# A change to a kernel

A Trainium2 kernel in raw Bass. Each change is traced through the code before it is run; then its result is given, and at the end why.

## The inputs

From the reference program:

~~~python
D_MODEL = 1024
BATCH = 1
SEQ = 1024
DEPTH = 1
DEC_BATCH = 8
DEC_SEQ = 1
PAST_LEN = 2048
PAGE_SIZE = 128
HEAD_DIM = 64
ATTN_WIDTH = D_MODEL // 2
N_HEADS = ATTN_WIDTH // HEAD_DIM
N_KV_HEADS = 2
Q_PER_KV = N_HEADS // N_KV_HEADS
KV_WIDTH = N_KV_HEADS * HEAD_DIM
WINDOW = 128
ROPE_THETA = 10000.0
LRU_WIDTH = D_MODEL - ATTN_WIDTH
LRU_HEADS = 8
LRU_BLOCK = LRU_WIDTH // LRU_HEADS
CONV_WIDTH = 4
LRU_C = 8.0
IN_WIDTH = ATTN_WIDTH + 2 * KV_WIDTH + 2 * LRU_WIDTH
SPLITS = [ATTN_WIDTH, ATTN_WIDTH + KV_WIDTH, ATTN_WIDTH + 2 * KV_WIDTH, ATTN_WIDTH + 2 * KV_WIDTH + LRU_WIDTH]
N_GROUPS = 4
EXPERTS_PER_GROUP = 8
TOP_K = 2
D_EXPERT = D_MODEL // 4
EPS = 1e-6
NEG_INF = -1e30
kernel_name = "hymba_rglru_swa_sink_hmoe_step"
~~~

The reference program's inputs, by name, type and shape:

~~~text
x_prompt: float32 [1, 1024, 1024]
x_sample: float32 [8, 1, 1024]
cache_k_win: float32 [1, 8, 128, 2, 64]
cache_v_win: float32 [1, 8, 128, 2, 64]
state_conv: float32 [1, 8, 3, 512]
state_lru_h: float32 [1, 8, 512]
ln1_g: float32 [1, 1024]
w_in: float32 [1, 1024, 1792]
w_conv: float32 [1, 4, 512]
b_conv: float32 [1, 512]
w_rg_a: float32 [1, 8, 64, 64]
b_rg_a: float32 [1, 512]
w_rg_x: float32 [1, 8, 64, 64]
b_rg_x: float32 [1, 512]
lru_lambda: float32 [1, 512]
attn_sinks: float32 [1, 8]
gn_attn: float32 [1, 512]
gn_lru: float32 [1, 512]
w_out: float32 [1, 1024, 1024]
ln2_g: float32 [1, 1024]
w_router_grp: float32 [1, 1024, 4]
b_router_grp: float32 [1, 4]
w_router_exp: float32 [1, 1024, 32]
b_router_exp: float32 [1, 32]
w_exp_gate: float32 [1, 4, 8, 1024, 256]
w_exp_up: float32 [1, 4, 8, 1024, 256]
w_exp_down: float32 [1, 4, 8, 256, 1024]
final_g: float32 [1024]
~~~

## The kernel

This version passes the check below. Parts that the changes do not touch are left out, as marked.

~~~python
from contextlib import ExitStack
import numpy as np
import concourse.bass as bass
from concourse import mybir
F32 = mybir.dt.float32
BF16 = mybir.dt.bfloat16
I32 = mybir.dt.int32
U32 = mybir.dt.uint32
ALU = mybir.AluOpType
ACT = mybir.ActivationFunctionType
AX_X = mybir.AxisListType.X
ds = bass.ds
P = 128
D_MODEL = 1024
KD = D_MODEL // P
SEQ = 1024
NDEC = 8
TOKENS = SEQ + NDEC
NPT = SEQ // P
NT = NPT + 1
TURN = [NPT] + list(range(NPT))
DO = D_MODEL // 4
HEAD_DIM = 64
N_HEADS = 8
N_KV = 2
WINDOW = 128
ATTN = N_HEADS * HEAD_DIM
KV = N_KV * HEAD_DIM
QKV = ATTN + 2 * KV
DQ = QKV // 4
LRU = D_MODEL - ATTN
NFT = LRU // P
CONV = 4
# ... lines 34 to 39 stand in the diff
N_PER_GROUP = 8
NE = N_GROUPS * N_PER_GROUP
NR = N_GROUPS + NE
D_EXPERT = D_MODEL // 4
KF = D_EXPERT // P
TOPK = 2
CAP = P
SLOTS = 96
STRIP = 32
PER_E = SLOTS // STRIP
PER_R = P // STRIP
NU = NE * SLOTS // P
MAXC = -(-(TOKENS - SLOTS) // CAP)
NCOL = NU + NE * MAXC
NQ = P // STRIP
CHUNK_D = D_MODEL // NQ
NSTRIP = PER_R * NU
MAXV = TOPK * TOKENS // (SLOTS + 1) + 1
NG = 6
ND = 7
NX = 3
XCUT = [0, P, 2 * P, 4 * P, 6 * P, TOKENS]
XPART = [0, 1, 2, 2, 3, 3, 4, 4, 4]
NEXT_X = [(), (2,), (3,), (4,), (5,), (6,), (7, 8), (), ()]
NO = 3
HALF = D_MODEL // 2
GUW = KD * 2 * D_EXPERT
F_G, F_D = (NE - NG) % NG, (NE - ND) % ND
DNW = KF * D_MODEL
EPS = 1e-6
MASKED = -1e30
NOROW = 1 << 20
GELU_C = 0.7978845608028654
GELU_A = 0.044715
C_W, C_B, C_BA, C_BX, C_LAM, C_GN, C_ST, C_H0 = 0, 4, 5, 6, 7, 8, 9, 33
C_N = 41
O_XS, O_HS, O_XL, O_HL, O_N = 0, 8, 16, 19, 20
K_ID, K_UP, K_MASK, K_LOW, K_CS, K_THR, K_IE, K_IV, K_VALID = 0, 128, 256, 768, 896, 1472, 1480, 1512, 1536
K_Q = 1536 + NT
K_N = K_Q + 1
class Count:
    def __init__(self):
        self.base, self.n = 0, 0
    def up(self):
        self.n += 1
        return 1
    def now(self):
        return self.base + self.n
    def at(self, base):
        self.base, self.n = base, 0
def build(nc, a):
    xtab = nc.dram_tensor("xtab", (TOKENS, D_MODEL), F32).ap()
    ypair = nc.dram_tensor("ypair", (TOPK * TOKENS, D_MODEL), F32).ap()
    rowlist = nc.dram_tensor("rowlist", (CAP * NCOL, 2), I32).ap()
    toklist = nc.dram_tensor("toklist", (STRIP * PER_R * NCOL, 1), I32).ap()
    x2d = nc.dram_tensor("x2d", (TOKENS, D_MODEL), F32).ap()
    vnew = nc.dram_tensor("vnew", (NDEC, KV), F32).ap()
    with ExitStack() as ctx:
        def sb(name, shape, dt=F32):
            return ctx.enter_context(nc.sbuf_tensor(name, shape, dt))
        def sem(name):
            return ctx.enter_context(nc.semaphore(name))
        class Region:
            def __init__(self, t):
                self.t, self.words, self.at = t, t.shape[-1], 0
            def cut(self, *shape):
                n = int(np.prod(shape))
                v = self.t[:, self.at:self.at + n]
                self.at += n
                assert self.at <= self.words, (self.at, self.words)
                if len(shape) == 2:
                    v = v.rearrange("p (a b) -> p a b", a=shape[0])
                if len(shape) == 3:
                    v = v.rearrange("p (a b c) -> p a b c", a=shape[0], b=shape[1])
                return v
            def phase(self, at=0):
                self.at = at
# ... lines 117 to 125 left out
        chp = sb("chp", [P, NFT, C_N])
        drv = sb("drv", [P, NFT, 4])
# ... lines 128 to 137 left out
        rot = sb("rot", [P, 2, ATTN + KV])
        smo = sb("smo", [P, NFT, O_N])
        ident = cst[:, K_ID:K_ID + P]
        upper = cst[:, K_UP:K_UP + P]
        lower = cst[:, K_LOW:K_LOW + P]
        vd = sb("vd", [P, 2, KV])
        n_e, n_c, n_b = 2 * GUW + DNW, KD * D_MODEL, KD * NT * P
        n_a = n_e + n_c + n_b
        big = sb("BIG", [P, n_a + KD * NT * P])
        RA = Region(big[:, n_a:])
        xT_all = RA.cut(KD, NT * P)
        RA.phase()
        x2_all = RA.cut(NT, D_MODEL)
        xr = [xin[:, 0, :], xin[:, 1, :], x2_all[:, 0, :]]
        RB = Region(big[:, n_e + n_c:n_a])
        mT_all = RB.cut(KD, NT * P)
        RB.phase(NFT * NT * P)
        PT = RB.cut(4, 512)
        turned = RB.cut(2 * (ATTN + KV))
        t1 = turned[:, 0:ATTN + KV]
        t2 = turned[:, ATTN + KV:]
        dg = turned[:, 0:NT * P]
        sqa = RB.cut(2, 4, P)
        RC = Region(big[:, n_e:n_e + n_c])
        wqkv = RC.cut(KD, QKV)
        wxy1 = RC.cut(KD, 2 * P)
        RC.phase()
        wout = RC.cut(KD, D_MODEL)
        KQ = KD * QKV // D_MODEL
        wgu = [big[:, i * GUW:(i + 1) * GUW] for i in range(2)]
        wgu += [big[:, n_e + i * GUW:n_e + (i + 1) * GUW] for i in range(2)]
        wgu += [big[:, n_a + D_MODEL + i * GUW:n_a + D_MODEL + (i + 1) * GUW] for i in range(2)]
        wdn = [big[:, 2 * GUW:n_e]]
        wdn += [big[:, n_e + n_c + i * DNW:n_e + n_c + (i + 1) * DNW] for i in range(4)]
        wdn += [xin.rearrange("p a b -> p (a b)"), big[:, n_a - D_MODEL:n_a + D_MODEL]]
        RE = Region(big[:, 0:n_e])
        wxy0 = RE.cut(KD, 2 * P)
        wgate = RE.cut(2, 2 * P)
        v_all = RE.cut(NT + 1, KV)
        kT_all = RE.cut((NT + 1) * P)
        rbc = RE.cut(NT * P)
# ... lines 179 to 186 stand in the diff
        E = RD.cut(4, 512)
        qT = RD.cut(4, P)
        u_sb = RD.cut(ATTN + KV)
        rs = RD.cut(N_HEADS)
        mx = RD.cut(N_HEADS)
        nm = RD.cut(N_HEADS)
        dsink = RD.cut(N_HEADS)
        es = RD.cut(N_HEADS)
        den = RD.cut(N_HEADS)
        rinv = RD.cut(N_HEADS)
        RD.phase()
        xlb = RD.cut(CONV - 1 + TOKENS)
        cT = RD.cut(TOKENS)
        yb = RD.cut(TOKENS)
        inn = RD.cut(TOKENS)
        trs = xlb[:, CONV - 1:]
        tib = RD.cut(TOKENS)
        wv = RD.cut(TOKENS)
        sqh = RD.cut(TOKENS)
        sqacc = RD.cut(TOKENS)
        sqb = inn
        sm8 = RD.cut(4, 8)
        sa_mx = RD.cut(8)
        sa_es = RD.cut(8)
        sa_sum = RD.cut(8)
        saS = xin[:, 0, :]
        saP = xin[:, 1, 0:NDEC * N_HEADS]
        saT = xin[:, 1, P:P + NFT * NDEC].rearrange("q (a b) -> q a b", a=NFT)
        RD.phase()
        xn = RD.cut(2, D_MODEL)
        xT2 = RD.cut(KD, P)
        g2b = RD.cut(D_MODEL)
        x2t = RD.cut(512)
        lg = RD.cut(8)
        le = RD.cut(NE)
        top = RD.cut(8)
        eg = RD.cut(4)
        ohg = RD.cut(4)
        lem = RD.cut(N_PER_GROUP, N_GROUPS)
        les = RD.cut(8)
        toe = RD.cut(8)
# ... lines 228 to 250 left out
        RE.phase()
        yp5 = RE.cut(NT - 4, TOPK * D_MODEL)
# ... lines 253 to 281 left out
        x_rstd = sem("x_rstd")
        xT_in4 = sem("xT_in4")
        xs_ok = sem("xs_ok")
        s_ps = sem("s_ps")
        nmax_ok = sem("nmax_ok")
        exp_ok = sem("exp_ok")
        es_ok = sem("es_ok")
        qkv_ps = sem("qkv_ps")
        u_ok = sem("u_ok")
        v_ok = sem("v_ok")
        pt_ps = sem("pt_ps")
        pta_ok = sem("pta_ok")
        ptd_ok = sem("ptd_ok")
        o_ps = sem("o_ps")
        rot_ok = sem("rot_ok")
        qkT_ps = sem("qkT_ps")
        qT_ok = sem("qT_ok")
        en_ok = sem("en_ok")
        vd_ok = sem("vd_ok")
        kT_ok = sem("kT_ok")
        attn_ok = sem("attn_ok")
        sqa_ok = sem("sqa_ok")
        asq_ok = sem("asq_ok")
        drv_ok = sem("drv_ok")
        expl_ok = sem("expl_ok")
        diag_ok = sem("diag_ok")
        rbc_ps = sem("rbc_ps")
        rbc_ok = sem("rbc_ok")
        xl_ps = sem("xl_ps")
        yg_ps = sem("yg_ps")
        gt_ps = sem("gt_ps")
        xl_ok = sem("xl_ok")
        conv_ok = sem("conv_ok")
        y_ok = sem("y_ok")
        gate_ok = sem("gate_ok")
        s_ok = sem("s_ok")
        a_ok = sem("a_ok")
        y2_ok = sem("y2_ok")
        inn_ok = sem("inn_ok")
        th_ok = sem("th_ok")
        sqrt_ok = sem("sqrt_ok")
# ... lines 323 to 329 stand in the diff
        sa_q = sem("sa_q")
        sa_s = sem("sa_s")
        sa_e = sem("sa_e")
        sa_n = sem("sa_n")
        sa_pt = sem("sa_pt")
        sa_pte = sem("sa_pte")
        sa_pv = sem("sa_pv")
        sa_m = sem("sa_m")
        sa_sq = sem("sa_sq")
        ss_ps = sem("ss_ps")
        varal_ok = sem("varal_ok")
        ral_ok = sem("ral_ok")
        smo_out = sem("smo_out")
        kwin_out = sem("kwin_out")
        kv_dec = sem("kv_dec")
        wout_in = [sem("wout_in0"), sem("wout_in1")]
        op_ps = sem("op_ps")
        x2_ok = sem("x2_ok")
        ss2_ok = sem("ss2_ok")
        var2_ok = sem("var2_ok")
        rs2_ok = sem("rs2_ok")
        xn_ok = sem("xn_ok")
        xT2_ps = sem("xT2_ps")
        xT2a_ok = sem("xT2a_ok")
        xT2d_ok = ptd_ok
        XT2D_OK = 2 * NPT
        r_ps = sem("r_ps")
        lgx_ok = sem("lgx_ok")
        ege_ok = sem("ege_ok")
        top_ok = sem("top_ok")
        eexp_ok = sem("eexp_ok")
        M_ok = sem("M_ok")
        rk_ps = sem("rk_ps")
        idx_ok = sem("idx_ok")
        dec_ok = sem("dec_ok")
        lists_init = sem("lists_init")
        lists_in = sem("lists_in")
        tscat = [sem("tscat0"), sem("tscat1")]
        tl_in = sem("tl_in")
        cnt_ok = sem("cnt_ok")
        vtab_ok = sem("vtab_ok")
# ... lines 371 to 391 left out
        dve_done = sem("dve_done")
# ... lines 393 to 433 left out
        def trig(t, at):
            return cst[:, K_CS + 64 * t + at:K_CS + 64 * t + at + 32].rearrange("q (o c) -> q o c", o=1)\
# ... lines 436 to 439 left out
        def _(sp):
            def load_x(t, p, rows, sems):
                sp.dma_start(xin[0:rows, p, :], a["x"][ds(t * P, rows), :]).then_inc(sems[p], 16)
# ... lines 443 to 454 left out
            sp.dma_start(chp[:, :, :], a["chp"]).then_inc(sinks_in, 16)
# ... lines 456 to 474 left out
            sp.dma_start(a["s_c"], a["conv_old"][:, 1:CONV - 1, :]).then_inc(kv_dec, 16)
# ... lines 476 to 504 left out
            def load_x2(i):
                t = TURN[i]
                rows = P if t < NPT else NDEC
                sp.dma_start(xr[i % NX][0:rows], a["x"][ds(t * P, rows), :]).then_inc(x_in2[i % NX], 16)
            for i in range(NX):
                load_x2(i)
            sp.wait_ge(lru_ok, NFT + 1)
            sp.dma_start(a["rec"], smo[:, :, :]).then_inc(smo_out, 16)
# ... lines 513 to 572 left out
            assert gone == NE - 1
# ... lines 574 to 577 left out
            def load_more(at):
                e = sp.value_load(vtab[0:1, at], min_val=0, max_val=NE - 1)
                sp.dma_start(wgu[F_G], a["wexp"][ds(e, 1), :, 0:GUW].rearrange("o p n -> (o p) n")).then_inc(gu_in[F_G], 16)
                sp.dma_start(wdn[F_D], a["wexp"][ds(e, 1), :, GUW:].rearrange("o p n -> (o p) n")).then_inc(dn_in[F_D], 16)
# ... lines 582 to 584 left out
            sp.dma_start(x2_all[:, 0:NPT, :], x2d[0:SEQ, :].rearrange("(t p) d -> p t d", p=P)).then_inc(x2_in, 16)
            sp.dma_start(x2_all[0:NDEC, NPT, :], x2d[SEQ:TOKENS, :]).then_inc(x2_in, 16)
            with sp.If(nv > 1):
                with sp.Fori(1, nv) as v:
                    sp.wait_ge(gu_ps, v + NU)
                    sp.wait_ge(y_ps, 2 * v + 2 * NU)
                    load_more(ds(v, 1))
# ... lines 592 to 614 left out
        def _(pool):
# ... lines 616 to 621 left out
            pool.memset(mT_all[:, 0:NFT, SEQ:], 0.0).then_inc(mem0, 1)
# ... lines 623 to 654 left out
            def gelu_poly(f):
# ... lines 656 to 659 left out
                nc.gpsimd.tensor_tensor(inn, inn, yb, ALU.mult).then_inc(inn_ok, 1)
            with pool.Fori(0, NFT - 1) as f:
                gelu_poly(f)
                pool.wait_ge(sqb_ok, f + 2)
                nc.gpsimd.tensor_tensor(sqacc, sqacc, sqb, ALU.add).then_inc(pool_done, 1)
# ... lines 665 to 696 left out
            def gather(n):
# ... lines 698 to 701 left out
                for j in range(PER_R):
                    pool.indirect_dma_start(xg[:, p3, j * CHUNK_D:(j + 1) * CHUNK_D], None,
                                            xtab.rearrange("t (q e) -> (t q) e", q=NQ),
                                            bass.IndirectOffsetOnAxis(pid[:, PER_R * n + j:PER_R * n + j + 1].bitcast(U32), 0),
                                            bounds_check=NQ * TOKENS - 1, oob_is_err=False).then_inc(xg_in[p3], 16)
            def gather_rows(v, col):
                nc.gpsimd.tensor_copy(pidg[:, 0, :], lists[:, ds(col, 1), 0]).then_inc(pidg_ok, 1)
                pool.wait_ge(pidg_ok, v + 1)
                alone(pool)
                pool.indirect_dma_start(xg[:, 0, :], None, xtab,
                                        bass.IndirectOffsetOnAxis(pidg[:, 0, :].bitcast(U32), 0),
                                        bounds_check=TOKENS - 1, oob_is_err=False).then_inc(xg_in[0], 16)
            def spread(u, col):
# ... lines 715 to 717 left out
                nc.gpsimd.tensor_copy(pids[:, p2, :], lists[:, ds(col, 1), 1]).then_inc(pids_ok, 1)
# ... lines 719 to 722 left out
                pool.indirect_dma_start(ypair, bass.IndirectOffsetOnAxis(pids[:, p2, :].bitcast(U32), 0),
                                        yo[:, p2, :], None,
                                        bounds_check=TOPK * TOKENS - 1, oob_is_err=False).then_inc(yo_out[p2], 16)
# ... lines 726 to 741 left out
            with pool.If(nv > 1):
# ... lines 743 to 745 left out
                with pool.Fori(1, nv) as v:
                    col = pool.value_load(vtab[0:1, ds(v + MAXV + 1, 1)], min_val=0, max_val=NCOL - 1)
                    pool.wait_ge(xgT_ps, 2 * v + 2)
                    gather_rows(v + 1, col)
                    col = pool.value_load(vtab[0:1, ds(v + MAXV, 1)], min_val=0, max_val=NCOL - 1)
# ... lines 751 to 758 left out
            with pool.Fori(0, NT) as t:
                pool.wait_ge(var3_ok, t + 1)
                root(rs3[:, ds(t, 1)], ss3[:, ds(t, 1)], rs3_ok)
        @block.scalar
        def _(act):
            A = nc.scalar.activation
            for first_pass in (gate_ok, s_ok, sqb_ok, ss2_ok, ss3_ok, yoa_ok):
                act.sem_inc(first_pass, 1)
            def scale_x(c):
                act.wait_ge(xT_in[c], 16)
                for k in range(KD):
                    xk = xT_all[:, k, XCUT[c]:XCUT[c + 1]]
                    o = A(xk, xk, ACT.Copy, scale=g1[:, k:k + 1])
# ... lines 772 to 779 left out
            def evict_qkv(t):
# ... lines 781 to 784 left out
                if t < NPT:
                    A(u_sb[:, 0:ATTN], PS[:, 0, :], ACT.Copy, scale=rsx[:, t:t + 1])
                    A(u_sb[:, ATTN:], PS[:, 1, 0:KV], ACT.Copy, scale=rsx[:, t:t + 1]).then_inc(u_ok, 1)
                    A(v_all[:, t + 1, :], PS[:, 1, KV:2 * KV], ACT.Copy, scale=rsx[:, t:t + 1]).then_inc(v_ok, 1)
                    return
                r8 = rsx[0:NDEC, t:t + 1]
                for j in range(3):
                    A(u_sb[0:NDEC, j * DQ:(j + 1) * DQ], PS[32 * j:32 * j + NDEC, 0, 0:DQ], ACT.Copy, scale=r8)
                A(u_sb[0:NDEC, 3 * DQ:], PS[96:96 + NDEC, 0, 0:ATTN + KV - 3 * DQ], ACT.Copy, scale=r8).then_inc(u_ok, 1)
                A(v_all[0:NDEC, t + 1, :], PS[96:96 + NDEC, 0, ATTN + KV - 3 * DQ:DQ], ACT.Copy, scale=r8).then_inc(v_ok, 1)
# ... lines 795 to 797 left out
            def square_x(t):
                act.wait_ge(x_in[t % 2], 16 * (t // 2 + 1))
                if t >= 1:
                    act.wait_ge(x_sq, t)
                A(junk[:, :], xin[:, t % 2, :], ACT.Square, accum_out=ssx[:, t:t + 1]).then_inc(x_sq, 1)
            def evict_q(t):
                act.wait_ge(qkT_ps, 2 * t + 1)
                A(qT.rearrange("q a c -> q (a c)"), PS[:, q_bank(t), :], ACT.Copy, scale=HEAD_DIM ** -0.5).then_inc(qT_ok, 1)
            scale_x(0)
            square_x(0)
            act.wait_ge(expl_ok, 1)
            A(drv[:, :, 0], drv[:, :, 0], ACT.Exp, scale=-1.0).then_inc(drv_ok, 1)
            scale_x(1)
            square_x(1)
            evict_qkv(0)
            scale_x(2)
            evict_q(0)
            evict_qkv(1)
            for t in range(1, NT):
                b = t - 1
                softmax(b)
                if t == NT - 2:
                    evict_qkv(NT - 1)
                for n in NEXT_X[t]:
                    square_x(n)
                if t in (2, 4):
                    scale_x(2 + t // 2)
                for lo in range(2):
                    act.wait_ge(pt_ps, 2 * b + 1 + lo)
                    A(PT[:, lo, :], PS[:, SBANK[2 * lo], :], ACT.Copy).then_inc(pta_ok, 1)
                evict_q(t)
                if t < NT - 2:
                    evict_qkv(t + 1)
                act.wait_ge(o_ps, b + 1)
                if b >= 2:
                    act.wait_ge(asq_ok, b - 1)
                A(sqa[:, b % 2].rearrange("q a c -> q (a c)"), PS[:, 6, :], ACT.Square).then_inc(sqa_ok, 1)
            act.wait_ge(par_in, 16 * 8)
            act.wait_ge(sa_s, 1 + 8 + 1)
            A(saS[0:8, :], saS[0:8, :], ACT.Exp)
            A(sa_es[0:8, :], sa_mx[0:8, :], ACT.Exp, bias=sinkc[:, :], scale=-1.0).then_inc(sa_e, 1)
            act.wait_ge(sa_m, 2)
            A(saP[:, 0:NFT * NDEC], saT.rearrange("q a b -> q (a b)"), ACT.Square).then_inc(sa_sq, 1)
            for k in range(KD):
# ... lines 842 to 869 stand in the diff
            act.wait_ge(ral_ok, 1)
            for j in range(4):
                o = A(decA[:, j * DO:(j + 1) * DO], PS[32 * j:32 * j + NDEC, 4, 0:DO], ACT.Copy, scale=ral[0:NDEC, NPT:NT])
            o.then_inc(dec_ok, 1)
            act.wait_ge(op_ps, 2)
            act.wait_ge(ral_ok, 2)
            for j in range(4):
                o = A(decL[:, j * DO:(j + 1) * DO], PS[32 * j:32 * j + NDEC, 5, 0:DO], ACT.Copy, scale=rll[0:NDEC, NPT:NT])
            o.then_inc(dec_ok, 1)
            for i in range(NT):
                t = TURN[i]
                rows = P if t < NPT else NDEC
                def square_x2():
                    act.wait_ge(x2_ok, 2 * i + 2)
                    act.wait_ge(ss2_ok, i + 1)
                    A(junk[0:rows, :], xr[i % NX][0:rows], ACT.Square, accum_out=ss2[0:rows, t:t + 1]).then_inc(ss2_ok, 1)
                def evict_x2(half):
                    act.wait_ge(xT2_ps, 2 * i + half + 1)
                    if t == NPT:
                        act.wait_ge(xT2_ps, 2)
                        src = PS[:, 7, 32 * half:32 * half + 32]
                    else:
                        src = PS[:, t_bank(i, half), :]
                    A(xT2[:, 4 * half:4 * half + 4, 0:rows], src.rearrange("q (a c) -> q a c", a=4), ACT.Copy).then_inc(xT2a_ok, 1)
                if i < NT - 1:
                    square_x2()
                if i >= 1:
                    act.wait_ge(r_ps, i)
                evict_x2(0)
                if i < NT - 1:
                    evict_x2(1)
                else:
                    square_x2()
                act.wait_ge(lgx_ok, i + 1)
                A(eg, lg[:, 0:4], ACT.Exp, bias=sc[:, 0:1], accum_out=sc[:, 1:2]).then_inc(ege_ok, 1)
                act.wait_ge(top_ok, i + 1)
                A(sc[:, 3:4], toe[:, 1:2], ACT.Exp, bias=sc[:, 2:3]).then_inc(eexp_ok, 1)
            last = TURN[NT - 1]
            act.wait_ge(xn_ok, NT)
            act.dma_start(xtab[last * P:(last + 1) * P, :], xn[:, (NT - 1) % 2, :]).then_inc(xt_out[(NT - 1) % 2], 16)
            act.dma_start(x2d[last * P:(last + 1) * P, :], xr[(NT - 1) % NX]).then_inc(x2_out[(NT - 1) % NX], 16)
# ... lines 911 to 919 left out
            def unit_th(u):
                n, p2, p3, r2, r3 = u
                act.wait_ge(gu_ps, n + 1)
                A(hh[:, p2, :], PS[:, 2 + p2, 0:D_EXPERT], ACT.Tanh, scale=0.5).then_inc(th2_ok, 1)
# ... lines 924 to 949 left out
            with act.If(nv > 1):
                with act.Fori(1, nv) as v:
# ... lines 952 to 956 left out
            for t in range(NT):
# ... lines 958 to 960 left out
                A(junk[0:rows, 0:HALF], PS[0:rows, t % 4, :], ACT.Square, accum_out=ss3[0:rows, t:t + 1]).then_inc(ss3_ok, 1)
                act.wait_ge(x3_ok, t + 1)
                A(junk[0:rows, HALF:], x2_all[0:rows, t, HALF:], ACT.Square, accum_out=ss3b[0:rows, t:t + 1]).then_inc(ss3_ok, 1)
        @block.vector
        def _(dve):
            V = nc.vector
            for first_pass in (lru_ok, xl_ok, y_ok, yod_ok):
# ... lines 968 to 1006 left out
            def gain(b):
                dve.wait_ge(sqa_ok, b + 1)
                V.tensor_tensor(mT_all[:, 0:NFT, b * P:(b + 1) * P], PS[:, 6, :].rearrange("q (a c) -> q a c", a=NFT),
# ... lines 1010 to 1026 left out
            lam = chp[:, :, C_LAM]
            e_, z_, q_ = drv[:, :, 0], drv[:, :, 1], drv[:, :, 2]
# ... lines 1029 to 1053 left out
            V.tensor_scalar(drv[:, :, 0], chp[:, :, C_BA], 0.5, None, ALU.mult).then_inc(dve_done, dq.up())
            V.tensor_scalar(drv[:, :, 1], chp[:, :, C_BX], 0.5, None, ALU.mult).then_inc(dve_done, dq.up())
            dve.wait_ge(dve_done, dq.now())
            V.tensor_scalar(drv[:, :, 3], q_, -2.0, None, ALU.mult).then_inc(dve_done, dq.up())
# ... lines 1058 to 1084 left out
            dve.wait_ge(kT_ok, NT)
            for lo in range(2):
                half = slice(64 * lo, 64 * lo + 64)
                V.tensor_copy(Qs[half, :, lo::2], qT[half, :, 0:NDEC].rearrange("q k b -> q b k"))
            V.tensor_copy(kTs[:, :, 0], kT_all[:, P + SEQ:P + SEQ + NDEC]).then_inc(sa_q, 1)
            gain(NPT - 1)
            dve.wait_ge(rbc_ps, 1)
            V.tensor_copy(rbc[:, 0:1024].rearrange("q (a c) -> q a c", a=2), PS[:, 3:5, :])
            V.tensor_copy(rbc[:, 1024:1024 + P], PS[:, 5, 0:P]).then_inc(rbc_ok, 1)
            dve.wait_ge(rbc_ok, 1)
            dve.wait_ge(asq_ok, NPT)
            dve.wait_ge(qkT_ps, 2 * NT)
            V.memset(xlb[:, 0:CONV - 1], 0.0).then_inc(dve_done, dq.up())
            dve.wait_ge(dve_done, dq.now())
            dve.wait_ge(sa_s, 8)
            V.tensor_copy(saS[0:8, :].rearrange("q (a c) -> q a c", a=2), PS[0:8, 6:8, :]).then_inc(dve_done, dq.up())
            dve.wait_ge(dve_done, dq.now())
            s3 = saS[0:8, :].rearrange("q (b c) -> q b c", b=NDEC)
            V.reduce_max(sa_mx[0:8, :], s3, AX_X).then_inc(dve_done, dq.up())
            dve.wait_ge(dve_done, dq.now())
            V.tensor_scalar(sa_mx[0:8, :], sa_mx[0:8, :], sinkc[:, :], None, ALU.max).then_inc(sa_s, 1)
            dve.wait_ge(sa_s, 9)
            def bc8(ap):
                return ap.rearrange("q (m o) -> q m o", o=1).to_broadcast([8, NDEC, P])
            V.tensor_tensor(s3, s3, bc8(sa_mx[0:8, :]), ALU.subtract).then_inc(sa_s, 1)
            dve.wait_ge(sa_e, 1)
            V.reduce_sum(sa_sum[0:8, :], s3, AX_X).then_inc(dve_done, dq.up())
            dve.wait_ge(dve_done, dq.now())
            V.tensor_tensor(sa_sum[0:8, :], sa_sum[0:8, :], sa_es[0:8, :], ALU.add).then_inc(dve_done, dq.up())
            dve.wait_ge(dve_done, dq.now())
            V.reciprocal(sa_sum[0:8, :], sa_sum[0:8, :]).then_inc(dve_done, dq.up())
            dve.wait_ge(dve_done, dq.now())
            V.tensor_tensor(s3, s3, bc8(sa_sum[0:8, :]), ALU.mult).then_inc(sa_n, 1)
            dve.wait_ge(sa_pt, NDEC)
            V.tensor_copy(saP, PS[:, 6, 0:NDEC * N_HEADS]).then_inc(sa_pte, 1)
            dve.wait_ge(sa_pv, NDEC)
            for lo in range(2):
                half = slice(64 * lo, 64 * lo + 64)
                V.tensor_copy(saT[half], PS[half, 7, 0:64].rearrange("q (b t two) -> q t b two", two=2, b=NDEC)[:, :, :, lo]).then_inc(dve_done, dq.up())
            dve.wait_ge(dve_done, dq.now())
            for lo in range(2):
                half = slice(64 * lo, 64 * lo + 64)
# ... lines 1127 to 1142 stand in the diff
                                    rbc[:, c * CHUNK:(c + 1) * CHUNK], ALU.mult).then_inc(xl_ok, 1)
                dve.wait_ge(xl_ok, 3 * f + 4)
                for j in range(CONV):
                    wj = cp[:, C_W + j:C_W + j + 1]
                    dst, src = cT[:, 0:SEQ], xlb[:, j:j + SEQ]
                    dds = cT[:, SEQ:TOKENS]
                    srs = cp[:, C_ST + 8 * j:C_ST + 8 * j + 8] if j < CONV - 1 else xlb[:, CONV - 1 + SEQ:CONV - 1 + TOKENS]
# ... lines 1150 to 1169 stand in the diff
                dve.wait_ge(a_ok, f + 1)
                V.scalar_tensor_tensor(tib, wv, 1.0, tib, ALU.add, ALU.mult).then_inc(dve_done, dq.up())
                dve.wait_ge(dve_done, dq.now())
                dve.wait_ge(sqrt_ok, f + 1)
# ... lines 1174 to 1194 stand in the diff
                .then_inc(varal_ok, 1)
            V.memset(cnt, 0.0).then_inc(dve_done, dq.up())
            V.memset(lg, -3e38).then_inc(dve_done, dq.up())
            dve.wait_ge(dve_done, dq.now())
            decA, decL = xn[0:NDEC, 1, :], xn[0:NDEC, 0, :]
            dve.wait_ge(dec_ok, 1)
            dve.wait_ge(x_in2[0], 16)
            V.tensor_tensor(decA, decA, xr[0][0:NDEC], ALU.add).then_inc(dve_done, dq.up())
            dve.wait_ge(ss_ps, 2)
            V.tensor_scalar(vll[:, 0:NPT], PS[:, 7, 256:256 + NPT], 1.0 / LRU, EPS, ALU.mult, ALU.add)
            V.tensor_scalar(vll[0:NDEC, NPT:NT], PS[0:NDEC, 7, 256 + NPT:256 + NT], 1.0 / LRU, EPS, ALU.mult, ALU.add)\
                .then_inc(varal_ok, 1)
            dve.wait_ge(dve_done, dq.now())
            dve.wait_ge(dec_ok, 2)
            for n in range(2):
                cols = slice(512 * n, 512 * n + 512)
                V.tensor_tensor(xr[0][0:NDEC, cols], decA[:, cols], decL[:, cols], ALU.add).then_inc(x2_ok, 1)
            dve.wait_ge(ral_ok, 2)
            def x2_half(i, n):
                t, x = TURN[i], xr[i % NX]
                cols = slice(512 * n, 512 * n + 512)
                dve.wait_ge(x_in2[i % NX], 16 * (i // NX + 1) + X_IN2[i % NX])
                dve.wait_ge(op_ps, 2 * i + n + 1)
                dve.wait_ge(x2_ok, 2 * i + n)
                V.scalar_tensor_tensor(x2t, PS[:, a_bank(i, n), :], ral[:, t:t + 1], x[:, cols], ALU.mult, ALU.add)\
                    .then_inc(dve_done, dq.up())
                dve.wait_ge(dve_done, dq.now())
                V.scalar_tensor_tensor(x[:, cols], PS[:, 2 * n + 1, :], rll[:, t:t + 1], x2t, ALU.mult, ALU.add)\
                    .then_inc(x2_ok, 1)
            def variance2(i):
                t = TURN[i]
                dve.wait_ge(ss2_ok, i + 2)
                V.tensor_scalar(var2[:, t:t + 1], ss2[:, t:t + 1], 1.0 / D_MODEL, EPS, ALU.mult, ALU.add).then_inc(var2_ok, 1)
            def norm2(i):
                t, p = TURN[i], i % 2
                rows = P if t < NPT else NDEC
                dve.wait_ge(rs2_ok, i + 1)
                if i == 0:
                    dve.wait_ge(pre_in, 16)
                    dve.wait_ge(x2_ok, 2)
                if i >= 2:
                    dve.wait_ge(xt_out[p], 16 * (i // 2))
# ... lines 1237 to 1424 left out
            with dve.If(nv > 1):
                with dve.Fori(1, nv) as v:
# ... lines 1427 to 1467 left out
        def _(pe):
# ... lines 1469 to 1479 left out
            def qkv(t, ks):
                if t >= 1 and ks[0] == 0:
                    pe.wait_ge(v_ok, t)
                for k in ks:
# ... lines 1484 to 1491 left out
                    else:
                        for j in range(4):
                            o = MM(PS[32 * j:32 * j + NDEC, 0, 0:DQ], xT_all[:, k, SEQ:TOKENS], wqkv[:, k, j * DQ:(j + 1) * DQ],
# ... lines 1495 to 1497 left out
            def turn_e(b):
                for lo in range(2):
                    for k in range(4):
                        h = 4 * lo + k
                        pe.wait_ge(en_ok, 8 * b + h + 1)
                        at = (h % 2) * 256 + P
                        o = TR(PS[:, SBANK[2 * lo], k * P:(k + 1) * P], E[:, h // 2, at:at + P], ident)
# ... lines 1505 to 1557 left out
            scores(NPT - 1)
            first_xl(0, range(2, KD))
            first_xl(2, range(6))
            turn_e(NPT - 1)
            turn_qk(NPT)
            first_xl(2, range(6, KD))
            values(NPT - 1)
            pe.wait_ge(diag_ok, 1)
            pe.wait_ge(kT_ok, NT)
            MM(PS[:, 3, :], ones[:, :], dg[:, 0:512], start=True, stop=True)
            MM(PS[:, 4, :], ones[:, :], dg[:, 512:1024], start=True, stop=True)
            MM(PS[:, 5, 0:P], ones[:, :], dg[:, 1024:1024 + P], start=True, stop=True).then_inc(rbc_ps, 1)
            pe.wait_ge(attn_ok, NPT)
            pe.wait_ge(sqa_ok, NPT)
            pe.wait_ge(qT_ok, NT)
            pe.wait_ge(sa_q, 1)
            for b in range(NDEC):
                MM(PS[0:8, 6 + b // 4, (b % 4) * P:(b % 4 + 1) * P], Qs[:, b, :], kTs[:, b, :], start=True, stop=True)\
                    .then_inc(sa_s, 1)
            def decode_turn():
                pe.wait_ge(sa_n, 1)
                for b in range(NDEC):
                    MM(PS[:, 6, 8 * b:8 * b + 8], saS[0:8, b * P:(b + 1) * P], ident[0:8, 0:8], start=True, stop=True)\
                        .then_inc(sa_pt, 1)
            def decode_values():
                pe.wait_ge(vnew_in, 16)
                pe.wait_ge(sa_pte, 1)
                for b in range(NDEC):
                    MM(PS[:, 7, 8 * b:8 * b + 8], Vs[:, b, :], saP[:, 8 * b:8 * b + 8], start=True, stop=True)\
                        .then_inc(sa_pv, 1)
            def gates(f, c):
                p = f % 2
                if c == 0:
                    pe.wait_ge(conv_ok, f + 1)
                for g in range(2):
                    if c > 0:
                        pe.wait_ge(gate_ok, 6 * f + 2 * (c - 1) + g + 2)
                    elif g == 0:
                        pe.wait_ge(gate_ok, 6 * f + 1)
                    MM(PS[:, 6 + g, 0:CHUNK], wgate[:, p, g * P:(g + 1) * P], cT[:, c * CHUNK:(c + 1) * CHUNK],
                       start=True, stop=True).then_inc(gt_ps, 1)
            def xl(f):
# ... lines 1600 to 1609 stand in the diff
                        if k == KD - 1:
                            o.then_inc(xl_ps, 1)
            pe.wait_ge(rbc_ok, 1)
            for f in range(NFT):
                p = f % 2
                if f > 0:
                    xl(f)
                pe.wait_ge(y_ok, 3 * f + 1)
                for k in range(KD):
                    if (f, k) == (0, 5):
# ... lines 1620 to 1632 stand in the diff
                    pe.wait_ge(x2_ok, 3)
                elif (i, n) == (3, 1):
                    pe.wait_ge(xT2a_ok, 4)
                elif i >= 3:
                    pe.wait_ge(x2_ok, 2 * i - 1 + n)
                for k in range(NFT):
                    MM(PS[:, a_bank(i, n), :], mT_all[:, k, t * P:(t + 1) * P], wout[:, k, 512 * n:512 * n + 512],
                       start=(k == 0), stop=(k == NFT - 1))
            def l_half(i, n):
                t = TURN[i]
                if i >= 2:
                    pe.wait_ge(x2_ok, 2 * i - 1 + n)
                for k in range(NFT):
                    o = MM(PS[:, 2 * n + 1, :], mT_all[:, NFT + k, t * P:(t + 1) * P], wout[:, NFT + k, 512 * n:512 * n + 512],
                           start=(k == 0), stop=(k == NFT - 1))
                o.then_inc(op_ps, 1)
            def dec_half(g):
                for k in range(NFT):
                    for j in range(4):
                        o = MM(PS[32 * j:32 * j + NDEC, 4 + g, 0:DO], mT_all[:, NFT * g + k, SEQ:TOKENS],
                               wout[:, NFT * g + k, j * DO:(j + 1) * DO], start=(k == 0), stop=(k == NFT - 1))
                        if g == 1 and k == NFT - 1 and j >= 2:
                            o.then_inc(op_ps, 1)
            def turn_x2(i, half):
                t = TURN[i]
                pe.wait_ge(x2_ok, 2 * i + half + 1)
                if i == 0:
                    pe.wait_ge(varal_ok, 2)
                elif (i, half) not in ((1, 1), (2, 1)):
                    pe.wait_ge(xT2a_ok, 2 if i == 1 else 2 * i - 1 + half)
                for k in range(4 * half, 4 * half + 4):
                    at = slice((k % 4) * P, (k % 4 + 1) * P)
                    if t == NPT:
                        o = MM(PS[:, 7, 8 * k:8 * k + 8], xr[i % NX][0:NDEC, k * P:(k + 1) * P], ident[0:8, 0:8],
                               start=True, stop=True)
                    else:
                        o = TR(PS[:, t_bank(i, half), at], xr[i % NX][:, k * P:(k + 1) * P], ident)
                o.then_inc(xT2_ps, 1)
            def router(i):
                rows = P if TURN[i] < NPT else NDEC
                if i == 0:
                    pe.wait_ge(drv_ok, 2)
# ... lines 1675 to 1708 left out
            pe.wait_ge(sqb_ok, NFT + 1)
            for t in range(NT):
                rows = P if t < NPT else NDEC
                at = slice(t * P, t * P + rows)
                MM(PS[0:rows, 7, 256 + t:257 + t], sqacc[:, at], ones[:, 0:1], start=True, stop=False)
                o = MM(PS[0:rows, 7, 256 + t:257 + t], sqb[:, at], ones[:, 0:1], start=False, stop=True)
            o.then_inc(ss_ps, 1)
            pe.wait_ge(lru_ok, NFT + 1)
# ... lines 1717 to 1766 left out
            def round_gu(u):
# ... lines 1768 to 1771 left out
                for k in range(KD):
                    for j in range(PER_R):
                        own = slice(STRIP * j, STRIP * j + STRIP)
                        at = j * CHUNK_D + k * STRIP
                        o = MM(PS[own, 2 + p2, :], xgT[:, p2, at:at + STRIP], wgu[expert(n, j) % NG][:, k * 512:(k + 1) * 512],
                               start=(k == 0), stop=(k == KD - 1))
                o.then_inc(gu_ps, 1)
            def round_y(u):
# ... lines 1780 to 1783 left out
                for half in range(2):
                    pe.wait_ge(yod_ok if half else yoa_ok, n + 1)
                    for k in range(KF):
                        at = k * D_MODEL + half * 512
                        for j in range(PER_R):
                            own = slice(STRIP * j, STRIP * j + STRIP)
                            o = MM(PS[own, 5 + half, :], hT[:, p2, k, own], wdn[expert(n, j) % ND][:, at:at + 512],
# ... lines 1791 to 1809 left out
            def unit_y(u):
# ... lines 1811 to 1813 left out
                for half in range(2):
                    pe.wait_ge(yod_ok if half else yoa_ok, n + 1)
                    for k in range(KF):
                        at = k * D_MODEL + half * 512
                        o = MM(PS[:, 5 + half, :], hT[:, p2, k, :], wdn[F_D][:, at:at + 512],
# ... lines 1819 to 1834 left out
            with pe.If(nv > 1):
                with pe.Fori(1, nv) as v:
# ... lines 1837 to 1877 left out
def layout(inputs):
# ... lines 1879 to 1895 left out
    chp = np.concatenate([
# ... lines 1897 to 1907 left out
    out = {
        "x": x, "xT": tiles(x.T),
        "cst": cst, "payload": pay, "g1": n["ln1_g"][0].reshape(KD, P).T, "g2c": n["ln2_g"][0].reshape(KD, P).T, "gna": gna,
        "sinkc": n["attn_sinks"][0][pair][:, None], "sinks": n["attn_sinks"][0], "chp": chp,
# ... lines 1912 to 1919 left out
OUTS = {"y": (TOKENS, D_MODEL), "p_k": (WINDOW, KV), "p_v": (WINDOW, KV), "s_k": (NDEC, WINDOW, KV),
        "s_v": (NDEC, WINDOW, KV), "s_c": (NDEC, CONV - 2, LRU), "rec": (P, NFT, O_N)}
def kernel(**inputs):
# ... lines 1923 to 1933 left out
    xs, hs, xlast, hlast = rows(O_XS, O_HS), rows(O_HS, O_XL), rows(O_XL, O_HL), rows(O_HL, O_N)
# ... lines 1935 to 1937 left out
    return (y[:SEQ].reshape(1, SEQ, D_MODEL), y[SEQ:].reshape(NDEC, 1, D_MODEL), r["out_p_k"].reshape(win),
            r["out_p_v"].reshape(win), xlast.reshape(1, 1, 3, LRU), hlast.reshape(1, 1, LRU),
            r["out_s_k"].reshape(swin), r["out_s_v"].reshape(swin), s_conv, hs.reshape(1, NDEC, LRU))
~~~

## The check

Each version is built for the chip and then run in the instruction-level simulator with its race detector on. The run must end, and the outputs must be finite and agree with the reference within bounds. A version can fail by a data race, a semaphore race, a deadlock, NaN or inf, wrong values, a read of memory that it has not written, or a refusal by the build. The simulator fills memory that was never written with NaN and refuses most reads of bytes that still belong to an earlier tile. The race detector takes semaphore waits and drains, with what follows from them, as order. Queue order serves between TensorE's matmuls and transposes, except in the row-tile case below; on another engine it does not order a compute instruction's write after an earlier compute instruction's read, whatever the distance. It also counts as data races, when nothing orders them, two engines on one PSUM bank and 32-partition quadrant, reads included; two matmuls from different row tiles of one tiling mode into one bank and quadrant; and two Pool instructions in which different Q7 cores both read or both write the same 16 partitions, the cores being counted from each operand's start partition. A wait on an engine's compute instruction covers its earlier compute instructions. Most reads of SBUF or PSUM bytes last written under another tensor's name are refused, padding included.

## Change 1, to the kernel above

~~~diff
--- before.py
+++ after.py
@@ -34,6 +34,8 @@
 CHUNK = TOKENS // 3
 PAST_LEN = 2048
 AHEAD = KD - 1
+GATES_IN_Y = 2
+GATES_AT = [(3, 4, 5), (0, 1, 2), (5, 6, 7), (5, 6, 7)]
 SBANK = (3, 4, 5, 7)
 NWARM = 18
 N_GROUPS = 4
@@ -179,8 +181,6 @@
         kTs = RE.cut(NDEC, P)
         Vs = RE.cut(NDEC, P)
         Qs = RE.cut(NDEC, N_HEADS)
-        cp = RE.cut(C_N)
-        dv = RE.cut(4)
         asq = RE.cut(SEQ)
         wxy = [wxy0, wxy1]
         RD = Region(sb("RD", [P, 9240])[:, :])
@@ -323,7 +323,6 @@
         out_ok = sem("out_ok")
         lru_ok = sem("lru_ok")
         sqb_ok = sem("sqb_ok")
-        cp_ok = sem("cp_ok")
         pre_in = sem("pre_in")
         vnew_out = sem("vnew_out")
         vnew_in = sem("vnew_in")
@@ -842,28 +841,36 @@
                 o = A(wr[:, k, :], wr[:, k, :], ACT.Copy, scale=g2c[:, k:k + 1])
             o.then_inc(drv_ok, 1)
             act.wait_ge(rbc_ok, 1)
-            with act.Fori(0, NFT) as f:
+            def square_y(f):
                 act.wait_ge(y_ok, 3 * f + 4)
                 act.wait_ge(pool_done, 2 * f + 1)
                 A(inn, yb, ACT.Square).then_inc(y2_ok, 1)
+            def square_out(f):
+                act.wait_ge(out_ok, f + 1)
+                A(sqb, yb, ACT.Square).then_inc(sqb_ok, 1)
+            for f in range(NFT):
+                dv = drv[:, f, :]
                 for c in range(3):
                     cols = slice(c * CHUNK, (c + 1) * CHUNK)
                     act.wait_ge(gt_ps, 6 * f + 2 * c + 1)
-                    if c == 0:
-                        act.wait_ge(cp_ok, f + 1)
                     A(trs[:, cols], PS[:, 6, 0:CHUNK], ACT.Tanh, bias=dv[:, 0:1], scale=0.5).then_inc(gate_ok, 1)
                     act.wait_ge(gt_ps, 6 * f + 2 * c + 2)
                     A(tib[:, cols], PS[:, 7, 0:CHUNK], ACT.Tanh, bias=dv[:, 1:2], scale=0.5).then_inc(gate_ok, 1)
+                    if c == 1 and f >= 1:
+                        square_out(f - 1)
                 act.wait_ge(gate_ok, 6 * f + 6 + 1)
+                if f == NFT - 1:
+                    square_y(f)
                 A(wv, trs, ACT.Exp, bias=dv[:, 3:4], scale=dv[:, 3:4]).then_inc(a_ok, 1)
                 act.wait_ge(a_ok, f + 1)
                 A(trs, trs, ACT.Tanh, bias=dv[:, 2:3], scale=dv[:, 2:3]).then_inc(s_ok, 1)
+                act.wait_ge(s_ok, f + 2)
+                A(sqh, trs, ACT.Sqrt, scale=0.25).then_inc(sqrt_ok, 1)
+                if f < NFT - 1:
+                    square_y(f)
                 act.wait_ge(inn_ok, f + 1)
                 A(inn, inn, ACT.Tanh, scale=GELU_C).then_inc(th_ok, 1)
-                act.wait_ge(s_ok, f + 2)
-                A(sqh, trs, ACT.Sqrt, scale=0.25).then_inc(sqrt_ok, 1)
-                act.wait_ge(out_ok, f + 1)
-                A(sqb, yb, ACT.Square).then_inc(sqb_ok, 1)
+            square_out(NFT - 1)
             A(warm[:, :], mhalf[:, :], ACT.Exp)
             decA, decL = xn[0:NDEC, 1, :], xn[0:NDEC, 0, :]
             act.wait_ge(ss_ps, 1)
@@ -1127,16 +1134,10 @@
                 V.tensor_tensor(mT_all[half, 0:NFT, SEQ:TOKENS], saT[half],
                                 gna[half, :].rearrange("q (m o) -> q m o", o=1).to_broadcast([64, NFT, NDEC]), ALU.mult)\
                     .then_inc(sa_m, 1)
-            N2 = 15
-            base2 = dq.base + dq.n
-            with dve.Fori(0, NFT) as f:
-                dq.at(f * N2 + base2)
+            def conv(f):
+                cp = chp[:, f, :]
                 dve.wait_ge(gate_ok, 6 * f + 1)
                 dve.wait_ge(s_ok, f + 1)
-                dve.wait_ge(lru_ok, f + 1)
-                V.tensor_copy(cp, chp[:, ds(f, 1), :].rearrange("q o c -> q (o c)"))
-                V.tensor_copy(dv, drv[:, ds(f, 1), :].rearrange("q o c -> q (o c)")).then_inc(cp_ok, 1)
-                dve.wait_ge(cp_ok, f + 1)
                 for c in range(3):
                     dve.wait_ge(xl_ps, 3 * f + c + 1)
                     V.tensor_tensor(xlb[:, CONV - 1 + c * CHUNK:CONV - 1 + (c + 1) * CHUNK], PS[:, c, 0:CHUNK],
@@ -1150,20 +1151,20 @@
                     if j == 0:
                         V.tensor_scalar(dst, src, wj, cp[:, C_B:C_B + 1], ALU.mult, ALU.add).then_inc(dve_done, dq.up())
                         V.tensor_scalar(dds, srs, wj, cp[:, C_B:C_B + 1], ALU.mult, ALU.add).then_inc(dve_done, dq.up())
-                        dve.wait_ge(dve_done, dq.now())
                     else:
                         V.scalar_tensor_tensor(dst, src, wj, dst, ALU.mult, ALU.add).then_inc(dve_done, dq.up())
                         V.scalar_tensor_tensor(dds, srs, wj, dds, ALU.mult, ALU.add).then_inc(dve_done, dq.up())
-                        dve.wait_ge(dve_done, dq.now())
-                V.tensor_copy(smo[:, ds(f, 1), O_XL:O_XL + 3], xlb[:, SEQ:SEQ + 3].rearrange("q (o c) -> q o c", o=1))
-                V.tensor_copy(smo[:, ds(f, 1), O_XS:O_XS + 8], xlb[:, CONV - 1 + SEQ:].rearrange("q (o c) -> q o c", o=1))\
-                    .then_inc(conv_ok, 1)
+                    dve.wait_ge(dve_done, dq.now())
+                V.tensor_copy(smo[:, f, O_XL:O_XL + 3], xlb[:, SEQ:SEQ + 3])
+                V.tensor_copy(smo[:, f, O_XS:O_XS + 8], xlb[:, CONV - 1 + SEQ:]).then_inc(conv_ok, 1)
+            def y_rows(f):
+                dve.wait_ge(sqb_ok, f + 1)
+                dve.wait_ge(lru_ok, f + 1)
                 for c in range(3):
                     dve.wait_ge(yg_ps, 3 * f + c + 1)
-                    if c == 0:
-                        dve.wait_ge(sqb_ok, f + 1)
                     V.tensor_tensor(yb[:, c * CHUNK:(c + 1) * CHUNK], PS[:, 3 + c, 0:CHUNK],
                                     rbc[:, c * CHUNK:(c + 1) * CHUNK], ALU.mult).then_inc(y_ok, 1)
+            def scan(f):
                 dve.wait_ge(gate_ok, 6 * f + 7)
                 V.scalar_tensor_tensor(tib, tib, 1.0, cT, ALU.add, ALU.mult).then_inc(dve_done, dq.up())
                 dve.wait_ge(dve_done, dq.now())
@@ -1174,21 +1175,28 @@
                 V.tensor_tensor(tib, tib, sqh, ALU.mult).then_inc(dve_done, dq.up())
                 dve.wait_ge(dve_done, dq.now())
                 V.tensor_tensor_scan(sqh[:, 0:SEQ], wv[:, 0:SEQ], tib[:, 0:SEQ], 0.0, ALU.mult, ALU.add).then_inc(dve_done, dq.up())
-                V.tensor_tensor(sm8[:, 0, :], wv[:, SEQ:], cp[:, C_H0:C_H0 + 8], ALU.mult).then_inc(dve_done, dq.up())
+                V.tensor_tensor(sm8[:, 0, :], wv[:, SEQ:], chp[:, f, C_H0:C_H0 + 8], ALU.mult).then_inc(dve_done, dq.up())
                 dve.wait_ge(dve_done, dq.now())
                 V.tensor_tensor(sqh[:, SEQ:], sm8[:, 0, :], tib[:, SEQ:], ALU.add).then_inc(dve_done, dq.up())
                 dve.wait_ge(dve_done, dq.now())
-                V.tensor_copy(smo[:, ds(f, 1), O_HS:O_HS + 8], sqh[:, SEQ:].rearrange("q (o c) -> q o c", o=1))
-                V.tensor_copy(smo[:, ds(f, 1), O_HL:O_HL + 1], sqh[:, SEQ - 1:SEQ].rearrange("q (o c) -> q o c", o=1))
+                V.tensor_copy(smo[:, f, O_HS:O_HS + 8], sqh[:, SEQ:])
+                V.tensor_copy(smo[:, f, O_HL:O_HL + 1], sqh[:, SEQ - 1:SEQ])
+            def out(f):
                 dve.wait_ge(th_ok, f + 1)
                 V.scalar_tensor_tensor(inn, inn, 1.0, yb, ALU.add, ALU.mult).then_inc(dve_done, dq.up())
                 dve.wait_ge(dve_done, dq.now())
                 V.scalar_tensor_tensor(yb, inn, 0.5, sqh, ALU.mult, ALU.mult).then_inc(out_ok, 1)
                 dve.wait_ge(out_ok, f + 1)
-                V.tensor_scalar(mT_all[:, ds(f + NFT, 1), 0:TOKENS].rearrange("q o c -> q (o c)"), yb,
-                                cp[:, C_GN:C_GN + 1], None, ALU.mult).then_inc(lru_ok, 1)
-                assert dq.n == N2, dq.n
-            dq.at(base2 + NFT * N2)
+                V.tensor_scalar(mT_all[:, f + NFT, 0:TOKENS], yb, chp[:, f, C_GN:C_GN + 1], None, ALU.mult).then_inc(lru_ok, 1)
+            conv(0)
+            y_rows(0)
+            for f in range(NFT):
+                scan(f)
+                if f < NFT - 1:
+                    conv(f + 1)
+                out(f)
+                if f < NFT - 1:
+                    y_rows(f + 1)
             dve.wait_ge(ss_ps, 1)
             V.tensor_scalar(val[:, 0:NPT], PS[:, 7, 272:272 + NPT], 1.0 / ATTN, EPS, ALU.mult, ALU.add)
             V.tensor_scalar(val[0:NDEC, NPT:NT], PS[0:NDEC, 7, 272 + NPT:272 + NT], 1.0 / ATTN, EPS, ALU.mult, ALU.add)\
@@ -1600,10 +1608,9 @@
                 p = f % 2
                 pe.wait_ge(wxy_in[p], 32 * (f // 2) + 32)
                 pe.wait_ge(xl_ok, 3 * f + 1)
-                late = 3 if f == 1 else 0
                 for k in range(KD):
-                    if k - late in (0, 1, 2):
-                        gates(f - 1, k - late)
+                    if f <= GATES_IN_Y and k in GATES_AT[f - 1]:
+                        gates(f - 1, k - GATES_AT[f - 1][0])
                     for c in range(3):
                         o = MM(PS[:, c, 0:CHUNK], wxy[p][:, k, 0:P], xT_all[:, k, c * CHUNK:(c + 1) * CHUNK],
                                start=(k == 0), stop=(k == KD - 1))
@@ -1620,13 +1627,13 @@
                         decode_turn()
                     if (f, k) == (0, 6):
                         decode_values()
+                    if f >= GATES_IN_Y and k in GATES_AT[f]:
+                        gates(f, k - GATES_AT[f][0])
                     for c in range(3):
                         o = MM(PS[:, 3 + c, 0:CHUNK], wxy[p][:, k, P:2 * P], xT_all[:, k, c * CHUNK:(c + 1) * CHUNK],
                                start=(k == 0), stop=(k == KD - 1))
                         if k == KD - 1:
                             o.then_inc(yg_ps, 1)
-            for c in range(3):
-                gates(NFT - 1, c)
             def a_half(i, n):
                 t = TURN[i]
                 if (i, n) == (2, 1):
~~~

### Trace

1. Hunks in order.
- Constants `GATES_IN_Y = 2`, `GATES_AT`.
- `cp`, `dv` cuts removed from RE; `asq` moves 45 words down, still behind `Qs`.
- Semaphore `cp_ok` removed.
- ScalarE: loop unrolled; `dv = drv[:, f, :]`; `square_y`, `square_out` moved; Sqrt now precedes the `inn` Tanh. Touches `inn`/`sqb`, `yb`, `trs`, `sqh`, `y2_ok`, `sqb_ok`, `out_ok`.
- VectorE: loop split into `conv`, `y_rows`, `scan`, `out`; `conv(f + 1)` runs before `out(f)`; the `lru_ok` wait moves from conv to `y_rows`.
- TensorE: `gates` placed by `GATES_AT`; trailing `gates(NFT - 1, c)` removed. Banks 0-2, 3-5, 6-7.

2. Counts. NFT = 4. `gate_ok`, `s_ok`, `sqb_ok`, `lru_ok`, `xl_ok`, `y_ok` start at 1. `sqb = inn`, and `trs = xlb[:, 3:]`. The Pool's `gelu_poly` waits (lines 656 to 659) and its tail are left out.

3. TensorE order. `xl(f)` runs for f = 1..3. With `f <= 2`: `xl(1)` holds gates(0) at k = 3,4,5 and `xl(2)` holds gates(1) at k = 0,1,2. With `f >= 2`: y(2) holds gates(2) and y(3) holds gates(3), at k = 5,6,7. Order: y0, xl1[g0], y1, xl2[g1], y2[g2], xl3, y3[g3]. Each gates(f) is issued once and in ascending f, so the `gt_ps` values 6f+1..6f+6 are unchanged. The argument `k - GATES_AT[..][0]` gives c = 0,1,2.

4. New ScalarE order: g0, Exp0, Tanh0, Sqrt0, square_y0, th0; g1(c0,c1), square_out0, g1(c2), Exp1, Tanh1, Sqrt1, square_y1, th1; g2(c0,c1), square_out1, g2(c2), Exp2, Tanh2, Sqrt2, square_y2, th2; g3(c0,c1), square_out2, g3(c2), square_y3, and so on. VectorE order: conv0, y_rows0, scan0, conv1, out0, y_rows1, scan1, conv2, out1, y_rows2, scan2, conv3, out2, y_rows3, scan3, out3.

5. Is there a cycle at f = 0, 1? conv1 needs `gate_ok >= 7`, `s_ok >= 2` and xl1; all follow from conv0. out0 needs th0, which follows square_y0 and y_rows0. TensorE: y1 needs `y_ok >= 4` (y_rows0); xl2 needs `xl_ok >= 7`, given by conv1; g1 needs `conv_ok >= 2`. square_out0 needs out0, which is free of g1. y_rows1 waits `sqb_ok >= 2` (square_out0), which sits behind g1 c1 on ScalarE; g1 c1 lies in xl2 after y1, and neither needs y_rows1. g1(c2) then proceeds. No cycle here.

6. Is there a cycle at f = 2? y2 waits `y_ok >= 7` (y_rows1). At k = 5, g2 c0 waits `conv_ok >= 3`; conv2 needs xl2, already issued, and `s_ok >= 3`. At k = 7, g2 c2 waits `gate_ok >= 12 + 2 + g + 2`, i.e. 16 and 17, the ScalarE c1 evictions, which come before square_out1 in ScalarE order. So y2 ends. y_rows2 waits `sqb_ok >= 3` (square_out1), which needs out1, before y_rows2 on VectorE. square_y2 comes after Sqrt2 and needs y_rows2, which does not depend on scan2. The chain resolves.

7. Is there a cycle at f = 3? xl3 waits `xl_ok >= 10` (conv2). y3 waits `y_ok >= 10` (y_rows2); g3 waits `conv_ok >= 4`; conv3 needs xl3 and `s_ok >= 4`. g3 c2 waits 22 and 23, the c1 evictions. square_out2 needs out2, which needs th2, earlier on ScalarE. square_y3 waits `y_ok >= 13`: y_rows3 needs y3 complete, `sqb_ok >= 4` (square_out2) and `lru_ok >= 4` (out2). `pool_done >= 7` needs the Pool add behind `sqb_ok >= 4`, met as well. scan3 then waits `a_ok >= 4`, issued right after square_y3. No deadlock shows in the printed lines.

8. `xlb`/`trs`. conv(f+1) overwrites `xlb[:, 3:]`. The ScalarE readers of `trs` are Exp(f), Tanh(f) and `A(sqh, trs, ACT.Sqrt`. `s_ok >= f+2` covers the first two. Sqrt(f) is covered by `dve.wait_ge(sqrt_ok, f + 1)` in scan(f), ahead of conv(f+1). The g(f) write of `trs` follows `gt_ps`, which follows `conv_ok`, incremented by the last reader of `xlb`.

9. `cT` and `tib`. conv(f+1) writes `cT` after scan(f) read it (`dve_done` waited) and after the gate matmuls read it (`gate_ok >= 6(f+1)+1`). g(f+1) writes `tib` after `conv_ok >= f+2`, which comes after scan(f). `wv`: Exp(f+1) is ordered the same way.

10. `inn`/`sqb`. square_out(f) writes it after `out_ok >= f+1`, which covers both VectorE accesses. square_y(f+1) writes it after `pool_done >= 2(f+1)+1` and `y_ok`; y_rows(f+1) waited on `sqb_ok >= f+2`, so square_out(f) is complete. th(f) waits `inn_ok`. These are closed by the quoted waits.

11. `yb`. y_rows(f+1) writes after `sqb_ok >= f+2` (ScalarE read) and `lru_ok >= f+2` (the VectorE read into `mT_all`); the Pool read is covered through `inn_ok`, `th_ok`, out(f).

12. `sqh`. Writer: Sqrt(f+1) on ScalarE. Readers of f on VectorE: `V.tensor_tensor(tib, tib, sqh, ALU.mult)` and the two `smo` copies in scan(f), covered by `conv_ok >= f+2`, and `V.scalar_tensor_tensor(yb, inn, 0.5, sqh, ...).then_inc(out_ok, 1)` in out(f). Does anything else? square_out(f) executes `act.wait_ge(out_ok, f + 1)` at c == 1 of iteration f+1, before Sqrt(f+1) on the same queue. That wait is on the reading instruction itself. Sqrt(0) follows `rbc_ok` and `conv_ok`, as its position after g0 shows.

13. `chp` and `drv` read directly. `drv` columns 0, 1, 3 are written on VectorE with `dve_done` increments; later `dve_done` waits precede conv0, and ScalarE reads follow `gt_ps` after `conv_ok`. Column 2 is written before column 3. conv's reads of `chp` are on the engine that read it for `drv`. All are fp32 `[P, 1]` slices starting at partition 0. `drv[:, f, 3:4]` lies within width 4; `C_H0 + 8 = 41 = C_N`.

14. PSUM. Banks 6 and 7 at g0: in xl1 after y0's decode matmuls; their VectorE readers precede conv0, so `conv_ok >= 1` covers them. Gate matmuls inside the y groups use banks 6, 7, so `start=True` does not clear the bits of banks 3-5, the zero region being one bank as the Trainium skill's page PSUM — Partial Sum Buffer states. After the loop, bank 7 column 256 is written behind `sqb_ok >= 5`, the last square_out, which covers g3's evictions. The matmuls of lines 1675 to 1708 are left out; they follow y3 on TensorE, and g3 c2's evictions stood just as close before them in the old order, now earlier.

15. Semaphores. Each count has one incrementing engine in fixed order; totals are unchanged (`sqb_ok` 5, `lru_ok` 5). `dq` now counts statically, with `base` still 0 and every `up()` counted, so later `dq.now()` values match. The removed `cp_ok` wait guarded only `cp` and `dv`. `smo[:, f, ..]` slices are two-dimensional on both sides. `smo` is read after `lru_ok >= 5`.

16. Weighing. No cycle closes in steps 5 to 7, subject to the Pool waits left out. The riskiest access is Sqrt(f+1) writing `sqh` while out(f) now runs later; `act.wait_ge(out_ok, f + 1)` in `square_out` closes it. The version is expected to pass.

Verdict before the run: it passes the check (chance of passing: 80 in 100).

### Result

The version passed the check.

## Why change 1 passed

A near version failed with a data race:

~~~text
RaceCondition: Single-core race (core 0)
WRITE(RD) without proper synchronization with prior op READ(RD) which is DVE instruction #453, but this WRITE is only synchronized with DVE instructions through #452.
Prior Instruction I-2901 : DVE TensorScalarPtr wait:S[out_ok]>=1 out=[dt.float32@BIG_set+23040:[[36864, 128], [1, 1032]]] in=[dt.float32@RD_set+2067:[[9240, 128], [1, 1032]], dt.float32@chp_set+8:[[164, 128], [1, 1]]] op0=AluOpType.mult reverse0=False op1=AluOpType.bypass reverse1=False apply_transpose=False is_tensor_scalar_addr=False is_scalar_tensor_tensor=False is_tensor_tensor_scan=False negate_second_output=False  update:S[lru_ok]++1
[cut]
~~~

From that version to this one:

~~~diff
--- before.py
+++ after.py
@@ -1160,4 +1160,5 @@
             def y_rows(f):
                 dve.wait_ge(sqb_ok, f + 1)
+                dve.wait_ge(lru_ok, f + 1)
                 for c in range(3):
                     dve.wait_ge(yg_ps, 3 * f + c + 1)
~~~

The exposed place is `yb`, which `y_rows(f + 1)` overwrites right after `out(f)` on VectorE. The last instruction of `out(f)`, `V.tensor_scalar(mT_all[:, f + NFT, 0:TOKENS], yb, ...).then_inc(lru_ok, 1)`, reads it. The near version's prior instruction I-2901 is that one for f = 0: it waits `out_ok>=1`, updates `lru_ok`, and reads `RD_set+2067` (`yb`: 1035 words of `xlb` plus 1032 of `cT`) and `chp_set+8` (`C_GN`). The write is cut from the message; in the printed code the next write to `yb` after that read is the first `tensor_tensor` in `y_rows(1)`, and the added wait stands ahead of it.

Without the added line, that write had `sqb_ok >= 2`, which follows `square_out(0)` and so `out_ok >= 1`. This covers VectorE only through the instruction before the read, hence "through #452" against #453.

The rule comes from the check and the message: outside TensorE, queue order does not order a compute instruction's write after an earlier compute instruction's read. `dve.wait_ge(lru_ok, f + 1)` in `y_rows(1)` asks for 2, the first-pass increment plus the read's own, so the read is complete. Before the change, the same wait stood at the head of the loop body; the change moved it to `y_rows`.

The Trainium skill's page VectorE: DVE Perf Modes measures stale reads after a same-engine write; it gives no measurement for a write after a read. The near version on a chip: not run.

The trace in hindsight. The forecast was right. Step 11 decided it: it named `lru_ok >= f+2` as the cover for the VectorE read of `yb` into `mT_all`, the pair in the near version's message. Step 16 ranked `sqh` as the riskiest access instead; its closing wait on `out_ok` is real. Step 13 is false in one detail: not all direct reads are `[P, 1]` slices, since `cp[:, C_ST + 8 * j:C_ST + 8 * j + 8]` and `chp[:, f, C_H0:C_H0 + 8]` are eight columns wide; this did not affect the verdict. Steps 5 to 7, 10 and 11 rested on the left-out Pool waits, steps 2 and 15 on the partly printed VectorE first-pass increments and start of `dq`, and step 14 on left-out matmuls. The pass settles, in the simulator, that none of these closes a cycle or leaves a race.

To carry over. When a VectorE loop is split into functions and reordered, check for each buffer it overwrites that a wait reaches the increment of the last reading instruction or of a later compute instruction of its engine, even when that reader is on the same engine, where an explicit drain between the two serves too. A wait chain through another engine may stop one instruction short.
